# A change to a kernel

A Trainium2 kernel in Tile for eight cores. Each change is traced through the code before it is run; then its result is given, and at the end why.

## The inputs

From the reference program:

~~~python
D_MODEL = 1024
BATCH = 1
SEQ = 512
DEPTH = 2
GRID_W = 64
CTX_LEN = 256
N_MIXERS = 2
N_HEADS = 16
HEAD_DIM = D_MODEL // N_HEADS
NA_KH = 8
NA_KW = 16
SWA_KV_HEADS = 4
SWA_GROUP = N_HEADS // SWA_KV_HEADS
SWA_WINDOW = 128
SWA_BLOCK = 128
D_FF = 4 * D_MODEL
ROPE_BASE = 10000.0
NORM_EPS = 1e-6
NEG_INF = -1e30
N_NA_LAYERS = (DEPTH + 1) // 2
N_SWA_LAYERS = DEPTH // 2
kernel_name = "hybrid_natten_swa_prefix_dit"
_drawn_inputs = setup_float32
def setup_float32(seed: int = 0) -> dict:
    key = jax.random.key(0)
    ks = jax.random.split(key, 24)
    f = jnp.float32
    d = D_MODEL
    kv_w = SWA_KV_HEADS * HEAD_DIM
    def nrm(k, shape, scale):
        return jax.random.normal(k, shape, f) * scale
    return {
        "x": nrm(ks[0], (BATCH, SEQ, d), 1.0),
        "c": nrm(ks[1], (BATCH, d), 1.0),
        "ctx": nrm(ks[2], (BATCH, CTX_LEN, d), 1.0),
        "c_ctx": nrm(ks[3], (d,), 1.0),
        "ada_w": nrm(ks[4], (DEPTH, d, 6 * d), 0.5 * d ** -0.5),
        "ada_b": nrm(ks[5], (DEPTH, 6 * d), 0.02),
        "g_mix": 1.0 + nrm(ks[6], (DEPTH, d), 0.02),
        "g_mlp": 1.0 + nrm(ks[7], (DEPTH, d), 0.02),
        "mlp_w1": nrm(ks[8], (DEPTH, d, D_FF), d ** -0.5),
        "mlp_w2": nrm(ks[9], (DEPTH, D_FF, d), D_FF ** -0.5),
        "na_wqkv": nrm(ks[10], (N_NA_LAYERS, d, 3 * d), d ** -0.5),
        "na_q_gain": 1.0 + nrm(ks[11], (N_NA_LAYERS, HEAD_DIM), 0.02),
        "na_k_gain": 1.0 + nrm(ks[12], (N_NA_LAYERS, HEAD_DIM), 0.02),
        "na_rpb": nrm(ks[13], (N_NA_LAYERS, N_HEADS, 2 * NA_KH - 1, 2 * NA_KW - 1), 0.1),
        "na_wo": nrm(ks[14], (N_NA_LAYERS, d, d), d ** -0.5),
        "swa_wqkv": nrm(ks[15], (N_SWA_LAYERS, d, d + 2 * kv_w), d ** -0.5),
        "swa_q_gain": 1.0 + nrm(ks[16], (N_SWA_LAYERS, HEAD_DIM), 0.02),
        "swa_k_gain": 1.0 + nrm(ks[17], (N_SWA_LAYERS, HEAD_DIM), 0.02),
        "swa_sink": nrm(ks[18], (N_SWA_LAYERS, N_HEADS), 0.5),
        "swa_wo": nrm(ks[19], (N_SWA_LAYERS, d, d), d ** -0.5),
    }
def setup_float32(seed=0):
    import zlib
    import numpy as np
    out = dict(_drawn_inputs(seed))
    spreads = {}
    factors = {'g_mix': 8.0,
     'g_mlp': 4.422,
     'na_q_gain': 8.0,
     'na_k_gain': 8.0,
     'na_rpb': 8.0,
     'swa_q_gain': 8.0,
     'swa_k_gain': 8.0,
     'swa_sink': 8.0}
    for name, (base, spread) in spreads.items():
        noise = np.random.default_rng([zlib.crc32(name.encode()), seed]).standard_normal(out[name].shape)
        drawn = base * np.exp(spread * noise) if base else spread * noise
        out[name] = __import__('jax').numpy.asarray(drawn.astype(out[name].dtype))
    for name, factor in factors.items():
        out[name] = (out[name] * factor).astype(out[name].dtype)
    return out
def setup_inputs():
    return {k: jnp.asarray(v).astype(jnp.bfloat16) for k, v in setup_float32(0).items()}
~~~

## The kernel

This version passes the check below. Parts that the changes do not touch are left out, as marked.

~~~python
import numpy as np
import ml_dtypes
from concourse import mybir
import concourse.bass as bass
BF = mybir.dt.bfloat16
F32 = mybir.dt.float32
FR = mybir.dt.float32r
I32 = mybir.dt.int32
AF = mybir.ActivationFunctionType
ALU = mybir.AluOpType
AX = mybir.AxisListType
G8 = [list(range(8))]
ALL = ("core_a", "core_b", "hbm")
EPS = 1e-6
NEG = -1e30
MAGIC = 1597463007
def input_shard_spec():
    return {
        "c": (None, ALL),
        "c_ctx": (ALL,),
        "ada_w": (None, ALL, None),
        "na_rpb": (None, ALL, None, None),
        "na_wo": (None, None, ALL),
        "swa_wo": (None, None, ALL),
        "swa_sink": (None, ALL),
        "mlp_w1": (None, None, ALL),
        "mlp_w2": (None, ALL, None),
    }
# ... lines 29 to 56 left out
def kernel(tc, ins, outs):
    nc = tc.nc
    V, S, P, T = nc.vector, nc.scalar, nc.gpsimd, nc.tensor
# ... lines 60 to 65 left out
    with ExitStack() as es:
        ET = mybir.EngineType
# ... lines 68 to 73 left out
        def sb(shape, dt, name=None):
            cnt[0] += 1
            return pool.tile(shape, dt, name=name or f"t{cnt[0]}")
        def wk(shape, dt, tag, bufs=2):
            cnt[0] += 1
            return work.tile(shape, dt, name=f"w{cnt[0]}", tag=tag, bufs=bufs)
        def tg(shape, dt, tag):
            cnt[0] += 1
            return pool.tile(shape, dt, name=f"g{cnt[0]}", tag=tag)
        def ps(shape, dt=F32):
            cnt[0] += 1
            return psp.tile(shape, dt, name=f"p{cnt[0]}", tag="ps")
        def psS(dt=F32):
            cnt[0] += 1
            return pss.tile([128, 1024], dt, name=f"s{cnt[0]}", tag="S")
        def after(inst, dep):
            tc.add_manual_dep(inst.ins, dep.ins.name, mybir.DependencyInfo(
                mybir.DependencyClass.Sync, mybir.DependencyReason.DATA), reason="load order")
        def bcast(dst, src, pat, stream, kind="repeat"):
            with tc.collective(replica_groups=G8, shared_outs=[dst], sems=1, stream=stream) as cc:
                (recv,) = cc.sems
                inc = cc.remote_dma_broadcast_einops(dst, src, remote_sem=recv, **{kind: pat})
                return cc.wait_inc(recv, inc, acquire=[dst])
        AGP = "R p f -> S p R f"
        A2AP = "R p S f -> S p R f"
# ... lines 99 to 107 left out
        wq0 = sb([128, 8, 384], BF, "wq0")
# ... lines 109 to 122 left out
        def wq_load(m):
            return nc.sync.dma_start(out=wq0[:, :, m * 128:m * 128 + 128],
                                     in_=ins["na_wqkv"][0].rearrange("(k p) f -> p k f", p=128)[:, :, bass.ds(pid * 128 + m * 1024, 128)])
# ... lines 126 to 156 left out
        X = sb([128, 2, 272], BF, "X")
# ... lines 158 to 170 left out
        def chained(inst):
            after(inst, chain[0])
            chain[0] = inst
        chain[0] = p0g
        chained(nc.sync.dma_start(out=adaw0[:, 2048:4096], in_=ins["ada_w"][0, :, 2048:4096]))
        chained(nc.sync.dma_start(out=adaw0[:, 4096:6144], in_=ins["ada_w"][0, :, 4096:6144]))
        wo, w1, w2 = {}, {}, {}
        def load_layer(i):
            tiles = sb if i == 0 else None
            wo[i] = sb([128, 8, 128], BF)
            w1[i] = sb([128, 8, 512], BF) if i == 0 else tg([128, 8, 512], BF, "whi0")
            w2[i] = sb([128, 4, 1024], BF) if i == 0 else tg([128, 4, 1024], BF, "whi1")
            chained(nc.sync.dma_start(out=wo[i][:], in_=ins["na_wo" if i == 0 else "swa_wo"][0].rearrange("(k p) f -> p k f", p=128)))
            w1v = ins["mlp_w1"][i].rearrange("(k p) f -> p k f", p=128)
            w2v = ins["mlp_w2"][i].rearrange("(k p) f -> p k f", p=128)
            for q in range(2):
                chained(nc.sync.dma_start(out=w1[i][:, q * 4:q * 4 + 4, :], in_=w1v[:, q * 4:q * 4 + 4, :]))
            for q in range(2):
                chained(nc.sync.dma_start(out=w2[i][:, q * 2:q * 2 + 2, :], in_=w2v[:, q * 2:q * 2 + 2, :]))
        load_layer(0)
        uG = {"C": tg([128, 8, 256], BF, "ugC"), "L": tg([128, 8, 512], BF, "ugL")}
        ms0 = {"C": sb([128, 2], F32), "L": sb([128, 4], F32)}
        def x_in(c, key, t0, g, ev):
            pt = psS(BF)
            for e in range(2):
                for j in range(2):
                    T.transpose(pt[:, e * 256 + j * 128:e * 256 + j * 128 + 128], xt[c][:, j, (g * 2 + e) * 128:(g * 2 + e) * 128 + 128], idb)
            dst = uG[key][:, g * 2:g * 2 + 2, t0 * 128:t0 * 128 + 256]
            src = pt[:, 0:512].rearrange("p (e t) -> p e t", e=2)
            if ev is V:
                V.tensor_copy(dst, src)
            else:
                S.copy(dst, src)
        def x_sq(c, key, t0):
            for j in range(2):
                sq = wk([128, 1024], BF, "sq", 1)
                S.activation(sq[:], xt[c][:, j, :], AF.Square, accum_out=ms0[key][:, t0 + j:t0 + j + 1])
        SQ = {}
        def ssq_send(c):
            pq = ps([128, 2])
            for j in range(2):
                T.matmul(pq[:, j:j + 1], SQ[c][:, j * 128:j * 128 + 128], onesc[:], start=True, stop=True)
            own_ = sb([128, 2], F32)
            V.tensor_copy(own_[:], pq[:])
            allq = sb([128, 8, 2], F32)
            bcast(allq[:], own_[:], AGP, "q" + c)
            QQ[c] = allq
        def stats_a(ms, nt, v):
            epsms = sb([128, nt], F32)
            V.tensor_scalar(epsms[:], ms[:], EPS / 1024, EPS * EPS, ALU.mult, ALU.add)
            ln = sb([128, nt], F32)
            S.activation(ln[:], ms[:], AF.Ln, bias=epst[:], scale=1.0 / 1024)
            st2 = sb([128, nt, 2], BF)
            P.memset(st2[:], 0.0)
            S.activation(st2[:, :, v], ln[:], AF.Exp, scale=0.5)
            rstd = sb([128, nt], F32)
            S.activation(rstd[:], ln[:], AF.Exp, scale=-0.5)
            r2 = sb([128, nt], FR)
            S.activation(r2[:], ln[:], AF.Exp, scale=-1.0)
            return dict(nt=nt, rstd=rstd, r2=r2, epsms=epsms, st2=st2)
        def stats_b(st):
            nt = st["nt"]
            pr = psS()
            for j in range(nt):
                T.matmul(pr[0:2, j * 128:j * 128 + 128], st["st2"][:, j, :], idb, start=True, stop=True)
            rows = sb([2, nt * 128], BF)
            S.copy(rows[:], pr[0:2, 0:nt * 128])
            st["rows"] = rows
        def st_a(c):
            ms = sb([128, 2], F32)
            V.tensor_reduce(ms[:], QQ[c][:].rearrange("p r j -> p j r"), AX.X, ALU.add)
            ST[c] = stats_a(ms, 2, VV[c])
        def st_b(c):
            stats_b(ST[c])
        QQ, ST = {}, {}
        VV = {"C": 1, "A": 0, "B": 0}
        sx = {}
        for g in range(4):
            x_in("C", "C", 0, g, V)
        x_sq("C", "C", 0)
        vps = psS(BF)
        T.transpose(vps[:, 0:24], vecA[:], idb[0:24, 0:24])
        vA = sb([128, 24], F32, "vA")
        V.tensor_copy(vA[:], vps[:, 0:24])
        mod0 = sb([128, 2, 8, 2], F32, "mod0")
        V.tensor_reduce(mod0[:].rearrange("p j s v -> p (j s v)"), part0G[:].rearrange("p r f -> p f r"), AX.X, ALU.add)
        V.tensor_tensor(mod0[:], mod0[:], vA[:, 0:16].rearrange("p (j s) -> p j s", j=2).unsqueeze(3).to_broadcast([128, 2, 8, 2]), ALU.add)
        a0 = sb([128, 8, 2], F32, "a0")
        V.scalar_tensor_tensor(a0[:], mod0[:, 1], 1.0, vA[:, 16:24].unsqueeze(2).to_broadcast([128, 8, 2]), ALU.add, ALU.mult)
        sh0 = sb([128, 8, 2], BF, "sh0")
        V.tensor_copy(sh0[:], mod0[:, 0])
        def brow(shG, w, width):
            pb = psS()
            for k in range(8):
                T.matmul(pb[0:2, 0:width], shG[:, k, :], w[:, k, :], start=(k == 0), stop=(k == 7))
            r = sb([2, width], BF)
            S.copy(r[:], pb[0:2, 0:width])
            return r
        whi, wlo = {}, {}
        def fold(v):
            whi[v] = tg([128, 8, 384], BF, f"whi{v}")
            wlo[v] = tg([128, 8, 256], BF, f"wlo{v}")
            for k in range(8):
                if v == 1 and k % 2 == 0:
                    S.activation(whi[v][:, k, :], wq0[:, k, :], AF.Copy, scale=a0[:, k, v:v + 1])
                else:
                    V.tensor_scalar(whi[v][:, k, :], wq0[:, k, :], a0[:, k, v:v + 1], None, ALU.mult)
        def fold_lo(v):
            for k in range(8):
                V.scalar_tensor_tensor(wlo[v][:, k, :], wq0[:, k, 0:256], a0[:, k, v:v + 1], whi[v][:, k, 0:256], ALU.mult, ALU.subtract)
        fold(1)
        fold_lo(1)
        fold(0)
        own = {}
        def own_mods(layer, adaw, js, stream):
            nm = len(js)
            pmS = psS()
            pm = pmS[:, 0:32 * nm].rearrange("p (s m v) -> p s m v", s=8, m=nm)
            for s in range(8):
                for mi, j in enumerate(js):
                    c0 = j * 1024 + s * 128
                    T.matmul(pm[:, s, mi, :], adaw[:, c0:c0 + 128], s4[:], start=True, stop=True)
            part = sb([128, 8, nm * 2], F32)
            V.tensor_reduce(part[:].rearrange("p s (m v) -> p s m v", v=2), pm.rearrange("p s m (e v) -> p s m v e", e=2), AX.X, ALU.add)
            rec = sb([128, 8, nm * 2], F32)
            bcast(rec[:], part[:], A2AP, stream, kind="rearrange")
            return rec
        def own_mods2(layer, rec, js):
            vT = vBT[:]
            nm = len(js)
            md = sb([128, nm, 2], F32)
            V.tensor_reduce(md[:].rearrange("p m v -> p (m v)"), rec[:].rearrange("p r f -> p f r"), AX.X, ALU.add)
            V.tensor_tensor(md[:], md[:], vT[:, layer * 6 + js[0]:layer * 6 + js[-1] + 1].unsqueeze(2).to_broadcast([128, nm, 2]), ALU.add)
            for mi, j in enumerate(js):
                own[layer, j] = md[:, mi, :]
        def amul(layer, j, grow):
            a = sb([128, 2], F32)
            V.tensor_scalar(a[:], own[layer, j], 1.0, vBT[:, grow - 24:grow - 23], ALU.add, ALU.mult)
            return a
        def gather_sh(lst, stream):
            n = len(lst)
            s_ = sb([128, n, 2], F32)
            for i, (l, j) in enumerate(lst):
                V.tensor_copy(s_[:, i, :], own[l, j])
            g = sb([128, 8, n * 2], F32)
            bcast(g[:], s_[:].rearrange("p n v -> p (n v)"), AGP, stream)
            return g
        def gather_sh2(g, n):
            res = []
            for i in range(n):
                b = sb([128, 8, 2], BF)
                V.tensor_copy(b[:], g[:, :, i * 2:i * 2 + 2])
                res.append(b)
            return res
        gqk = sb([128, 1], F32, "gqk")
        vBT = sb([128, 18], F32, "vBT")
        def vec_t():
            vps = psS(BF)
            T.transpose(vps[:, 0:18], vec[:], idb[0:18, 0:18])
            V.tensor_copy(vBT[:], vps[:, 0:18])
            V.scalar_tensor_tensor(gqk[:], vBT[:, 16:17], 0.125, vBT[:, 17:18], ALU.mult, ALU.mult)
        qT = {"C": sb([128, 256], FR, "qTC"), "L": tg([128, 512], FR, "qTL")}
        kT = {"C": tg([128, 256], FR, "kTC"), "L": tg([128, 512], FR, "kTL")}
        Vt = {("C", j): sb([128, 128], BF) for j in range(2)}
        Vt.update({("L", j): sb([128, 128], BF) for j in range(4)})
        Vs = [sb([128, 128], BF) for _ in range(3)]
        def qkv0_hi(c, v, tiles, zs, ks):
            for k in ks:
                for z, j in zip(zs, tiles):
                    T.matmul(z[:], uG[c][:, k, j * 128:j * 128 + 128], whi[v][:, k, :], start=(k == 0), stop=False)
        def qkv0_lo(c, v, tiles, zs, ks):
            for k in ks:
                for z, j in zip(zs, tiles):
                    T.matmul(z[:, 0:256], uG[c][:, k, j * 128:j * 128 + 128], wlo[v][:, k, :], start=False, stop=False)
        def qkv0_b(c, zs, tiles):
            st = sx[c]
            for i, j in enumerate(tiles):
                T.matmul(zs[i][:], st["rows"][:, j * 128:j * 128 + 128], b0[:], start=False, stop=True)
        def qkv0_fin(c, zs, tiles):
            st = sx[c]
            nt = len(tiles)
            ss = wk([128, nt, 4], F32, f"ss{nt}")
            ln = wk([128, nt, 4], F32, f"ln{nt}")
            rq = wk([128, nt * 4], F32, f"rq{nt}")
            for i, j in enumerate(tiles):
                sq = wk([128, 256], F32, "qsq")
                S.activation(sq[:], zs[i][:, 0:256], AF.Square)
                V.tensor_reduce(ss[:, i, :], sq[:].rearrange("p (h d) -> p h d", h=4), AX.X, ALU.add)
            for i, j in enumerate(tiles):
                S.activation(ln[:, i, :], ss[:, i, :], AF.Ln, bias=st["epsms"][:, j:j + 1], scale=1.0 / 64)
            S.activation(rq[:], ln[:].rearrange("p a b -> p (a b)"), AF.Exp, scale=-0.5)
            for i, j in enumerate(tiles):
                S.activation(Vt[c, j][:], zs[i][:, 256:384], AF.Copy, scale=st["rstd"][:, j:j + 1])
            qns = []
            for i, j in enumerate(tiles):
                qn = wk([128, 256], FR, "qn", 4)
                qns.append(qn)
                V.tensor_tensor(qn[:].rearrange("p (h d) -> p h d", h=4), zs[i][:, 0:256].rearrange("p (h d) -> p h d", h=4),
                                rq[:, i * 4:i * 4 + 4].unsqueeze(2).to_broadcast([128, 4, 64]), ALU.mult)
            return qns
        def qkv0_tr(c, qns, tiles):
            for qn, j in zip(qns, tiles):
                pt = psS()
                T.matmul(pt[:, 0:128], qn[:, 0:128], idr[:], start=True, stop=True)
                T.matmul(pt[:, 128:256], qn[:, 128:256], idr[:], start=True, stop=True)
                tok = slice(j * 128, j * 128 + 128)
                S.activation(qT[c][:, tok], pt[:, 0:128], AF.Copy, scale=gqk[:])
                V.tensor_copy(kT[c][:, tok], pt[:, 128:256])
        ucnt = [0]
        class Unit:
            def __init__(self, smm, n, vts, po, hh, post):
                self.smm, self.n, self.vts, self.po, self.hh, self.post = smm, n, vts, po, hh, post
                self.i = ucnt[0]
                ucnt[0] += 1
            def s(self):
                self.sp = psS()
                self.smm(self.sp)
            def mx(self):
                self.nm = wk([128, 1], F32, "nm", 4)
                V.reduce_max(self.nm[:], self.sp[:, 0:self.n], AX.X, negate=True)
                self.pr = wk([128, 641], BF, "pr", 3)
                self.l = wk([128, 1], F32, "l", 4)
                S.activation(self.pr[:, 0:self.n], self.sp[:, 0:self.n], AF.Exp, bias=self.nm[:], accum_out=self.l[:])
            def norm(self):
                w = len(self.vts) * 128
                V.reciprocal(self.l[:], self.l[:])
                self.pn = wk([128, 640], BF, "pn", 3)
                V.tensor_scalar(self.pn[:, 0:w], self.pr[:, 0:w], self.l[:], None, ALU.mult)
            def tr(self):
                w = len(self.vts) * 128
                tp = ps([128, w], BF)
                for t in range(len(self.vts)):
                    T.transpose(tp[:, t * 128:t * 128 + 128], self.pn[:, t * 128:t * 128 + 128], idb)
                self.PT = wk([128, 640], BF, "PT", 3)
                if self.i % 2:
                    S.copy(self.PT[:, 0:w], tp[:])
                else:
                    V.tensor_copy(self.PT[:, 0:w], tp[:])
            def pv(self):
                hh = self.hh
                if hh == 0:
                    self.po.append(ps([128, 128]))
                po = self.po[0]
                for t, vt in enumerate(self.vts):
                    T.matmul(po[hh * 64:hh * 64 + 64, :], vt, self.PT[:, t * 128:t * 128 + 128], start=(t == 0), stop=(t == len(self.vts) - 1))
                if self.post:
                    self.post(po)
        def run_units(us, fills):
            n = len(us)
            us[0].s()
            for i in range(n + 2):
                if i + 1 < n:
                    us[i + 1].s()
                if i < n:
                    us[i].mx()
                if 0 <= i - 2 < n:
                    us[i - 2].pv()
                if 0 <= i - 1 < n:
                    us[i - 1].norm()
                    us[i - 1].tr()
                for f in fills.get(i, ()):
                    f()
        oT = {c: sb([128, 256], BF, "oT" + c) for c in "CAB"}
        oG = {}
        def ag_o(c):
            oG[c] = tg([128, 8, 256], BF, "re" + c)
            bcast(oG[c][:], oT[c][:], AGP, c)
        def ev_o(c, b, last):
            def f(po):
                V.tensor_copy(oT[c][:, b * 128:b * 128 + 128], po[:])
                if last:
                    ag_o(c)
            return f
        def units_ctx():
            us = []
            for b in range(2):
                po = []
                for hh in range(2):
                    hs = slice(hh * 64, hh * 64 + 64)
                    def smm(sp, hs=hs, b=b):
                        T.matmul(sp[:, 0:256], qT["C"][hs, b * 128:b * 128 + 128], kT["C"][hs, :], start=True, stop=True)
                    us.append(Unit(smm, 256, [Vt["C", j][:, hs] for j in range(2)], po, hh, ev_o("C", b, b == 1) if hh else None))
            return us
        def units_lat():
            us = []
            for b in range(4):
                w0 = (0, 64, 192, 256)[b]
                vl = ((Vt["L", 0], Vt["L", 1]), (Vs[0], Vs[1]), (Vs[1], Vs[2]), (Vt["L", 2], Vt["L", 3]))[b]
                po = []
                for hh in range(2):
                    hs = slice(hh * 64, hh * 64 + 64)
                    def smm(sp, hs=hs, b=b, hh=hh, w0=w0):
                        q = qT["L"][hs, b * 128:b * 128 + 128]
                        T.matmul(sp[:, 0:256], rev, Bt[:, hh, (0, 1, 1, 2)[b], :], start=True, stop=False)
                        T.matmul(sp[:, 0:256], q, kT["L"][hs, w0:w0 + 256], start=False, stop=True)
                        T.matmul(sp[:, 256:512], q, kT["C"][hs, :], start=True, stop=True)
                    us.append(Unit(smm, 512, [t[:, hs] for t in (*vl, Vt["C", 0], Vt["C", 1])], po, hh,
                                   ev_o("AB"[b // 2], b % 2, b % 2 == 1) if hh else None))
            return us
        zC = [ps([128, 384]) for _ in range(2)]
        qkv0_hi("C", 1, (0, 1), zC, range(8))
        for g in range(4):
            qkv0_lo("C", 1, (0, 1), zC, (2 * g, 2 * g + 1))
            x_in("A", "L", 0, g, S)
        sx["C"] = stats_a(ms0["C"], 2, 1)
        stats_b(sx["C"])
        b0 = brow(sh0, wq0, 384)
        fold_lo(0)
        zA = [ps([128, 384]) for _ in range(2)]
        for g in range(4):
            qkv0_hi("L", 0, (0, 1), zA, (2 * g, 2 * g + 1))
            if g == 0:
                qkv0_b("C", zC, (0, 1))
                x_sq("A", "L", 0)
            x_in("B", "L", 2, g, V)
        x_sq("B", "L", 2)
        qnC = qkv0_fin("C", zC, (0, 1))
        xTo = {"C": sb([128, 256], BF, "xTC"), "L": sb([128, 512], BF, "xTL")}
        P.dma_start(out=xTo["C"][:].unsqueeze(1), in_=uG["C"][:, bass.ds(ppid, 1), :])
        P.dma_start(out=xTo["L"][:].unsqueeze(1), in_=uG["L"][:, bass.ds(ppid, 1), :])
        qkv0_lo("L", 0, (0, 1), zA, range(8))
        sx["L"] = stats_a(ms0["L"], 4, 0)
        vec_t()
        qkv0_tr("C", qnC, (0, 1))
        stats_b(sx["L"])
        qkv0_b("L", zA, (0, 1))
        qnA = qkv0_fin("L", zA, (0, 1))
        zB = [ps([128, 384]) for _ in range(2)]
        HB = lambda ks: (lambda: qkv0_hi("L", 0, (2, 3), zB, ks))
        LB = lambda ks: (lambda: qkv0_lo("L", 0, (2, 3), zB, ks))
        QB = {}
        def fin_b():
            qkv0_b("L", zB, (2, 3))
            qkv0_tr("L", qnA, (0, 1))
            QB["q"] = qkv0_fin("L", zB, (2, 3))
        def mods_0():
            QB["rec"] = own_mods(0, adaw0, [2, 3, 4, 5], "m")
        Bt = sb([128, 2, 3, 256], BF, "Bt")
        for hh in range(2):
            for t, base in ((0, 16), (1, 8), (2, 0)):
                xv = bass.AP(X[:].tensor, X[:, hh, base:base + 1].offset, [list(X[:].ap[0]), [1, 32], [31, 8]])
                P.tensor_tensor(Bt[:, hh, t, :].rearrange("p (k r) -> p k r", r=8), xv,
                                big[:, 512 + t * 256:768 + t * 256].rearrange("p (k r) -> p k r", r=8), ALU.add)
        a_mlp0, g0, sh_m0 = [None], [None], [None]
        def mods0_a():
            own_mods2(0, QB["rec"], [2, 3, 4, 5])
            a_mlp0[0] = amul(0, 4, 38)
            g0[0] = gather_sh([(0, 3)], "m")
        def mods0_b():
            sh_m0[0] = gather_sh2(g0[0], 1)[0]
        run_units(units_ctx(), {
            0: [HB(range(0, 4))],
            1: [HB(range(4, 8)), LB(range(0, 2))],
            2: [LB(range(2, 8))],
            3: [fin_b, mods_0],
            5: [lambda: qkv0_tr("L", QB["q"], (2, 3))],
        })
        for i, s in enumerate((64, 192, 320)):
            a, b = s // 128, s // 128 + 1
            P.tensor_copy(Vs[i][0:64, :], Vt["L", a][64:128, :])
            P.tensor_copy(Vs[i][64:128, :], Vt["L", b][0:64, :])
        hin = {"C": xTo["C"][:], "A": xTo["L"][:, 0:256], "B": xTo["L"][:, 256:512]}
        H, HID, PART, REC, T2 = {}, {}, {}, {}, {}
        def send_u(c, hn, a, v, n=256):
            u = tg([128, n], BF, "us" + c)
            S.activation(u[:], hn, AF.Copy, scale=a[:, v:v + 1])
            g = tg([128, 8, n], BF, "ug" + c)
            bcast(g[:], u[:], AGP, c)
            uG[c] = g
            SQ[c] = wk([128, 256], BF, "sqs", 3)
            S.activation(SQ[c][:], hn, AF.Square)
        def wo_u(c, layer, a):
            v = VV[c]
            py = ps([128, 256])
            for r in range(8):
                T.matmul(py[:], wo[layer][:, r, :], oG[c][:, r, :], start=(r == 0), stop=(r == 7))
            hn = sb([128, 256], F32)
            V.scalar_tensor_tensor(hn[:], py[:], own[layer, 2][:, v:v + 1], hin[c], ALU.mult, ALU.add)
            H[c] = hn
            send_u(c, hn[:], a, v)
        PZ = {}
        def mlp1_k(c, layer, ms):
            for m in ms:
                pz = ps([128, 256])
                PZ[c, m] = pz
                ms_ = slice(m * 128, m * 128 + 128)
                for k in range(8):
                    T.matmul(pz[:], w1[layer][:, k, ms_], uG[c][:, k, :], start=(k == 0), stop=False)
        def mlp1_b(c, layer, brows, ms):
            if c not in HID or HID[c][1] != layer:
                HID[c] = (tg([128, 4, 256], BF, "hi" + c), layer)
            hid = HID[c][0]
            for m in ms:
                pz = PZ[c, m]
                T.matmul(pz[:], brows[:, m * 128:m * 128 + 128], ST[c]["rows"][:], start=False, stop=True)
                rl = wk([128, 256], F32, "rl", 3)
                S.activation(rl[:], pz[:], AF.Relu)
                V.tensor_tensor(hid[:, m, :], rl[:], rl[:], ALU.mult)
        def mlp1(c, layer, brows, ms):
            mlp1_k(c, layer, ms)
            mlp1_b(c, layer, brows, ms)
        def mlp2(c, layer, s2s):
            hid = HID[c][0]
            if 0 in s2s:
                PART[c] = tg([128, 8, 256], BF, "ug" + c)
            part = PART[c]
            for s2 in s2s:
                pz = ps([128, 512])
                for e in range(2):
                    s_ = s2 * 2 + e
                    for m in range(4):
                        T.matmul(pz[:, e * 256:e * 256 + 256], w2[layer][:, m, s_ * 128:s_ * 128 + 128], hid[:, m, :], start=(m == 0), stop=(m == 3))
                dst = part[:, s2 * 2:s2 * 2 + 2, :].rearrange("p s f -> p (s f)")
                if s2 % 2:
                    V.tensor_copy(dst, pz[:])
                else:
                    S.copy(dst, pz[:])
        def a2a(c, layer):
            rec = tg([128, 8, 256], BF, "re" + c)
            bcast(rec[:], PART[c][:], A2AP, c, kind="rearrange")
            REC[c] = rec
            pr2 = psS()
            for j in range(2):
                T.matmul(pr2[:, j * 128:j * 128 + 128], ST[c]["r2"][:, j:j + 1].to_broadcast([128, 128]), idr[:], start=True, stop=True)
            t2 = tg([128, 256], F32, "t2" + c)
            S.activation(t2[:], pr2[:, 0:256], AF.Copy, scale=own[layer, 5][:, VV[c]:VV[c] + 1])
            T2[c] = t2
        def red(c):
            py = ps([128, 256])
            for r in range(8):
                T.matmul(py[:], idb, REC[c][:, r, :], start=(r == 0), stop=(r == 7))
            tmp = wk([128, 256], F32, "rt", 3)
            V.tensor_tensor(tmp[:], py[:], T2[c][:], ALU.mult)
            return tmp
        bm = {}
        def bm0():
            bm[0] = brow(sh_m0[0], w1[0], 512)
        run_units(units_lat(), {
            1: [mods0_a],
            2: [mods0_b, lambda: wo_u("C", 0, a_mlp0[0])],
            3: [bm0],
            4: [lambda: ssq_send("C")],
            5: [lambda: mlp1_k("C", 0, (0,))],
            6: [lambda: mlp1_k("C", 0, (1,))],
            7: [lambda: st_a("C"), lambda: st_b("C"), lambda: mlp1_b("C", 0, bm[0], (0, 1))],
            8: [lambda: mlp1("C", 0, bm[0], (2,)), lambda: wo_u("A", 0, a_mlp0[0])],
            9: [lambda: mlp1("C", 0, bm[0], (3,)), lambda: ssq_send("A")],
        })
        a_mlp0 = a_mlp0[0]
        adaw1 = tg([128, 6144], BF, "adaw")
        wq1 = tg([128, 8, 256], BF, "wlo1")
        for q in range(3):
            chained(nc.sync.dma_start(out=adaw1[:, q * 2048:q * 2048 + 2048], in_=ins["ada_w"][1, :, q * 2048:q * 2048 + 2048]))
        wv = ins["swa_wqkv"][0].rearrange("(k p) f -> p k f", p=128)
        chained(nc.sync.dma_start(out=wq1[:, :, 0:128], in_=wv[:, :, bass.ds(pid * 128, 128)]))
        nc.sync.dma_start(out=wq1[:, :, 128:192], in_=wv[:, :, bass.ds((pid // 2) * 64 + 1024, 64)])
        nc.sync.dma_start(out=wq1[:, :, 192:256], in_=wv[:, :, bass.ds((pid // 2) * 64 + 1280, 64)])
        load_layer(1)
        mlp2("C", 0, (0, 1))
        st_a("A")
        mlp2("C", 0, (2, 3))
        a2a("C", 0)
        wo_u("B", 0, a_mlp0)
        st_b("A")
        mlp1("A", 0, bm[0], (0, 1))
        ssq_send("B")
        mlp1("A", 0, bm[0], (2, 3))
        gbq = sb([128, 2, 64], F32, "gbq")
        P.tensor_scalar(gbq[:, 0, :], gb[:, 0, :], 0.125, None, ALU.mult)
        P.tensor_copy(gbq[:, 1, :], gb[:, 1, :])
        rA = sb([128, 4, 3, 64], F32, "rA")
        rB = sb([128, 4, 3, 64], F32, "rB")
        gsw = gbq[:].rearrange("p g (a s f) -> p g a s f", a=2, s=2)
        for j in range(4):
            for h_ in range(3):
                P.tensor_tensor(rA[:, j, h_], gbq[:, h_ // 2], rope[:, 0, j], ALU.mult)
                for s_ in range(2):
                    P.tensor_tensor(rB[:, j, h_].rearrange("p (a s f) -> p a s f", a=2, s=2)[:, :, s_, :],
                                    gsw[:, h_ // 2, :, 1 - s_, :],
                                    rope[:, 1, j].rearrange("p (a s f) -> p a s f", a=2, s=2)[:, :, s_, :], ALU.mult)
        h1 = sb([128, 512], F32, "h1")
        h1v = h1[:].rearrange("p (r c) -> p r c", r=8)
        def h_next(c, ci):
            t_ = red(c)
            hn = wk([128, 256], F32, "hn1")
            V.tensor_tensor(hn[:], t_[:], H[c][:], ALU.add)
            send_u(c, hn[:], a_mix1, 0)
            P.tensor_copy(h1v[:, :, ci * 32:ci * 32 + 32], hn[:].rearrange("p (c r) -> p r c", r=8))
        mlp2("A", 0, (0, 1))
        st_a("B")
        tC = red("C")
        hC = sb([128, 256], F32, "hC1")
        V.tensor_tensor(hC[:], tC[:], H["C"][:], ALU.add)
        rec1 = own_mods(1, adaw1, [0, 1, 2, 3, 4, 5], "m")
        mlp2("A", 0, (2, 3))
        a2a("A", 0)
        st_b("B")
        mlp1("B", 0, bm[0], (0, 1))
        own_mods2(1, rec1, [0, 1, 2, 3, 4, 5])
        a_mix1 = amul(1, 1, 37)
        a_mlp1 = amul(1, 4, 39)
        g1 = gather_sh([(1, 0), (1, 3)], "m")
        send_u("C", hC[:], a_mix1, 1)
        mlp1("B", 0, bm[0], (2, 3))
        ssq_send("C")
        h_next("A", 0)
        sh_q1, sh_m1 = gather_sh2(g1, 2)
        b_q1 = brow(sh_q1, wq1, 256)
        mlp2("B", 0, (0, 1))
        st_a("C")
        ssq_send("A")
        mlp2("B", 0, (2, 3))
        a2a("B", 0)
        q1T = tg([128, 512], FR, "qTL")
        k1T = tg([128, 512], FR, "kTL")
        v1T = sb([64, 512], BF, "v1T")
        kcT = tg([128, 256], FR, "kTC")
        V1 = sb([128, 4, 64], BF, "V1")
        Vc = [sb([128, 64], BF) for _ in range(2)]
        ZC, FC = [], {}
        def qkv1c_mm():
            for j in range(2):
                z = ps([128, 128])
                ZC.append(z)
                tok = slice(j * 128, j * 128 + 128)
                for k in range(8):
                    T.matmul(z[:], uG["C"][:, k, tok], wq1[:, k, 128:256], start=(k == 0), stop=False)
                T.matmul(z[:], ST["C"]["rows"][:, tok], b_q1[:, 128:256], start=False, stop=True)
        def qkv1c_fin():
            stC = ST["C"]
            ssc = wk([128, 2], F32, "ssc")
            rq = wk([128, 2], F32, "rqc")
            for j in range(2):
                sq = wk([128, 64], F32, "csq")
                S.activation(sq[:], ZC[j][:, 0:64], AF.Square, accum_out=ssc[:, j:j + 1])
            for j in range(2):
                S.activation(ssc[:, j:j + 1], ssc[:, j:j + 1], AF.Ln, bias=stC["epsms"][:, j:j + 1], scale=1.0 / 64)
            S.activation(rq[:], ssc[:], AF.Exp, scale=-0.5)
            for j in range(2):
                S.activation(Vc[j][:], ZC[j][:, 64:128], AF.Copy, scale=stC["rstd"][:, j:j + 1])
            kns = []
            for j in range(2):
                kn = wk([128, 2, 64], FR, "kn")
                V.scalar_tensor_tensor(kn[:], ZC[j][:, 0:64].unsqueeze(1).to_broadcast([128, 2, 64]), rq[:, j:j + 1],
                                       gbq[:, 1, :].unsqueeze(1).to_broadcast([128, 2, 64]), ALU.mult, ALU.mult)
                kns.append(kn)
            FC["kn"] = kns
        def qkv1c_tr():
            pt = psS()
            for j in range(2):
                T.matmul(pt[:, j * 128:j * 128 + 128], FC["kn"][j][:].rearrange("p a d -> p (a d)"), idr[:], start=True, stop=True)
            V.tensor_copy(kcT[:], pt[:, 0:256])
        ZS, FQ = {}, {}
        def qkv1_mm(c):
            ZS[c] = []
            for j in range(2):
                z = ps([128, 256])
                ZS[c].append(z)
                tok = slice(j * 128, j * 128 + 128)
                for k in range(8):
                    T.matmul(z[:], uG[c][:, k, tok], wq1[:, k, :], start=(k == 0), stop=False)
        def qkv1_fin(c, ci):
            st, zs = ST[c], ZS[c]
            ss = wk([128, 2, 3], F32, "ss1")
            ln = wk([128, 2, 3], F32, "ln1")
            rq = wk([128, 6], F32, "rq1")
            vvs, qks = [], []
            for j in range(2):
                z = zs[j]
                T.matmul(z[:], st["rows"][:, j * 128:j * 128 + 128], b_q1[:], start=False, stop=True)
                sq = wk([128, 192], F32, "qsq1")
                S.activation(sq[:], z[:, 0:192], AF.Square)
                V.tensor_reduce(ss[:, j, :], sq[:].rearrange("p (h d) -> p h d", h=3), AX.X, ALU.add)
            for j in range(2):
                S.activation(ln[:, j, :], ss[:, j, :], AF.Ln, bias=st["epsms"][:, j:j + 1], scale=1.0 / 64)
            S.activation(rq[:], ln[:].rearrange("p a b -> p (a b)"), AF.Exp, scale=-0.5)
            for j in range(2):
                vv = wk([128, 64], BF, "vv", 4)
                S.activation(vv[:], zs[j][:, 192:256], AF.Copy, scale=st["rstd"][:, j:j + 1])
                vvs.append(vv)
            sw = lambda ap, s_: ap.rearrange("p h (a s f) -> p (h a) s f", a=2, s=2)[:, :, s_, :]
            qns, t1s, t2s = [], [], []
            for j in range(2):
                jj = ci * 2 + j
                qn = wk([128, 3, 64], F32, "qn1")
                V.tensor_tensor(qn[:], zs[j][:, 0:192].rearrange("p (h d) -> p h d", h=3),
                                rq[:, j * 3:j * 3 + 3].unsqueeze(2).to_broadcast([128, 3, 64]), ALU.mult)
                t2 = wk([128, 3, 64], F32, "rt2")
                for s_ in range(2):
                    P.tensor_tensor(sw(t2[:], s_), sw(qn[:], 1 - s_), sw(rB[:, jj], s_), ALU.mult)
                qns.append(qn)
                t2s.append(t2)
            for j in range(2):
                t1 = wk([128, 3, 64], F32, "rt1")
                V.tensor_tensor(t1[:], qns[j][:], rA[:, ci * 2 + j], ALU.mult)
                t1s.append(t1)
            for j in range(2):
                qk = wk([128, 4, 64], FR, "qk1")
                t1, t2 = t1s[j], t2s[j]
                V.tensor_tensor(qk[:, 0:2], t1[:, 0:2], t2[:, 0:2], ALU.add)
                V.tensor_tensor(qk[:, 2:4], t1[:, 2:3].to_broadcast([128, 2, 64]), t2[:, 2:3].to_broadcast([128, 2, 64]), ALU.add)
                qks.append(qk)
            FQ[c] = (qks, vvs)
        def qkv1_tr(c, ci):
            qks, vvs = FQ[c]
            pt = psS()
            pv_ = psS(BF)
            for j in range(2):
                qkf = qks[j][:].rearrange("p a d -> p (a d)")
                T.matmul(pt[:, j * 128:j * 128 + 128], qkf[:, 0:128], idr[:], start=True, stop=True)
                T.matmul(pt[:, 512 + j * 128:512 + j * 128 + 128], qkf[:, 128:256], idr[:], start=True, stop=True)
                T.transpose(pv_[0:64, j * 128:j * 128 + 128], vvs[j][:], idb)
            nat = lambda ap: ap.rearrange("p (r c) -> p r c", r=8)[:, :, ci * 32:ci * 32 + 32]
            src = lambda ap: ap.rearrange("p (c r) -> p r c", r=8)
            S.copy(nat(q1T[:]), src(pt[:, 0:256]))
            V.tensor_copy(nat(k1T[:]), src(pt[:, 512:768]))
            S.copy(nat(v1T[:]), src(pv_[0:64, 0:256]))
        st_b("C")
        qkv1c_mm()
        qkv1_mm("A")
        qkv1c_fin()
        h_next("B", 1)
        st_a("A")
        st_b("A")
        qkv1c_tr()
        qkv1_fin("A", 0)
        ssq_send("B")
        b_m1 = brow(sh_m1, w1[1], 512)
        qkv1_mm("B")
        qkv1_tr("A", 0)
        st_a("B")
        st_b("B")
        qkv1_fin("B", 1)
        qkv1_tr("B", 1)
        pt = ps([128, 4, 64], BF)
        for t in range(4):
            T.transpose(pt[:, t, :], v1T[:, t * 128:t * 128 + 128], idb[0:64, 0:64])
        V.tensor_copy(V1[:], pt[:])
        hin = {"A": h1[:, 0:256], "B": h1[:, 256:512]}
        oT = {"A": sb([128, 256], BF, "o1A"), "B": sb([128, 256], BF, "o1B")}
        def units1(js):
            us = []
            for j in js:
                lo, hi = max(0, j - 1), min(3, j + 1)
                w = (hi - lo + 1) * 128
                po = []
                for hh in range(2):
                    hs = slice(hh * 64, hh * 64 + 64)
                    def smm(sp, hs=hs, j=j, hh=hh, lo=lo, hi=hi, w=w):
                        q = q1T[hs, j * 128:j * 128 + 128]
                        T.matmul(sp[:, 0:w], q, k1T[hs, lo * 128:hi * 128 + 128], start=True, stop=False)
                        if j > 0:
                            T.matmul(sp[:, 0:128], idb, mlo, start=False, stop=(j == 3))
                        if j < 3:
                            T.matmul(sp[:, w - 128:w], idb, mup, start=False, stop=True)
                        if w == 384:
                            T.matmul(sp[:, 384:512], q, kcT[hs, 0:128], start=True, stop=True)
                            T.matmul(sp[:, 512:640], q, kcT[hs, 128:256], start=True, stop=True)
                        else:
                            T.matmul(sp[:, w:w + 256], q, kcT[hs, :], start=True, stop=True)
                        T.matmul(sp[:, w + 256:w + 257], onesr[:], sinkr[:, hh:hh + 1], start=True, stop=True)
                    vts = [V1[:, t, :] for t in range(lo, hi + 1)] + [Vc[0][:], Vc[1][:]]
                    us.append(Unit(smm, w + 257, vts, po, hh, ev_o("AB"[j // 2], j % 2, j % 2 == 1) if hh else None))
            return us
        run_units(units1((0, 1, 2, 3)), {
            7: [lambda: wo_u("A", 1, a_mlp1)],
            9: [lambda: ssq_send("A")],
        })
        mlp1_k("A", 1, (0, 1))
        st_a("A")
        st_b("A")
        mlp1_b("A", 1, b_m1, (0, 1))
        wo_u("B", 1, a_mlp1)
        mlp1("A", 1, b_m1, (2, 3))
        ssq_send("B")
        mlp2("A", 1, (0, 1))
        st_a("B")
        mlp2("A", 1, (2, 3))
        a2a("A", 1)
        st_b("B")
        mlp1("B", 1, b_m1, (0, 1))
        mlp1("B", 1, b_m1, (2, 3))
        def final(c, ci):
            t_ = red(c)
            hf = sb([128, 256], BF)
            V.tensor_tensor(hf[:], t_[:], H[c][:], ALU.add)
            pt = ps([128, 256], BF)
            for j in range(2):
                T.transpose(pt[:, j * 128:j * 128 + 128], hf[:, j * 128:j * 128 + 128], idb)
            fin = sb([128, 2, 128], BF)
            V.tensor_copy(fin[:].rearrange("p j f -> p (j f)"), pt[:])
            fg = tg([128, 2, 8, 128], BF, ("wlo0", "ugC")[ci])
            bcast(fg[:], fin[:], "R p j f -> S p j R f", c)
            nc.sync.dma_start(out=out[0, ci * 256:ci * 256 + 256, :].rearrange("(j p) f -> p j f", p=128),
                              in_=fg[:].rearrange("p j r f -> p j (r f)"))
# ... lines 866 to 871 left out
~~~

## The check

Each version is built for the chip and then run in the instruction-level simulator with its race detector on. The run must end, and the outputs must be finite and agree with the reference within bounds. A version can fail by a data race, a semaphore race, a deadlock, NaN or inf, wrong values, a read of memory that it has not written, or a refusal by the build. The simulator fills memory that was never written with NaN and refuses most reads of bytes that still belong to an earlier tile. Tile gives a tile its slot at its first write; tiles of one tag take their slots in the order in which the code first writes them, while other ready work may be reordered; a deadlock over slots is found when the kernel is built. The race detector takes semaphore waits and drains, with what follows from them, as order. Queue order serves between TensorE's matmuls and transposes, except in the row-tile case below; on another engine it does not order a compute instruction's write after an earlier compute instruction's read, whatever the distance. It also counts as data races, when nothing orders them, two engines on one PSUM bank and 32-partition quadrant, reads included; two matmuls from different row tiles of one tiling mode into one bank and quadrant; and two Pool instructions in which different Q7 cores both read or both write the same 16 partitions, the cores being counted from each operand's start partition. A wait on an engine's compute instruction covers its earlier compute instructions. Most reads of SBUF or PSUM bytes last written under another tensor's name are refused, padding included.

## Change 1, to the kernel above

~~~diff
--- before.py
+++ after.py
@@ -210,11 +210,13 @@
             pq = ps([128, 2])
             for j in range(2):
                 T.matmul(pq[:, j:j + 1], SQ[c][:, j * 128:j * 128 + 128], onesc[:], start=True, stop=True)
-            own_ = sb([128, 2], F32)
-            V.tensor_copy(own_[:], pq[:])
-            allq = sb([128, 8, 2], F32)
-            bcast(allq[:], own_[:], AGP, "q" + c)
-            QQ[c] = allq
+            def post():
+                own_ = sb([128, 2], F32)
+                V.tensor_copy(own_[:], pq[:])
+                allq = sb([128, 8, 2], F32)
+                bcast(allq[:], own_[:], AGP, "q" + c)
+                QQ[c] = allq
+            return post
         def stats_a(ms, nt, v):
             epsms = sb([128, nt], F32)
             V.tensor_scalar(epsms[:], ms[:], EPS / 1024, EPS * EPS, ALU.mult, ALU.add)
@@ -234,14 +236,14 @@
             for j in range(nt):
                 T.matmul(pr[0:2, j * 128:j * 128 + 128], st["st2"][:, j, :], idb, start=True, stop=True)
             rows = sb([2, nt * 128], BF)
-            S.copy(rows[:], pr[0:2, 0:nt * 128])
             st["rows"] = rows
+            return lambda: S.copy(rows[:], pr[0:2, 0:nt * 128])
         def st_a(c):
             ms = sb([128, 2], F32)
             V.tensor_reduce(ms[:], QQ[c][:].rearrange("p r j -> p j r"), AX.X, ALU.add)
             ST[c] = stats_a(ms, 2, VV[c])
         def st_b(c):
-            stats_b(ST[c])
+            return stats_b(ST[c])
         QQ, ST = {}, {}
         VV = {"C": 1, "A": 0, "B": 0}
         sx = {}
@@ -264,8 +266,11 @@
             for k in range(8):
                 T.matmul(pb[0:2, 0:width], shG[:, k, :], w[:, k, :], start=(k == 0), stop=(k == 7))
             r = sb([2, width], BF)
-            S.copy(r[:], pb[0:2, 0:width])
-            return r
+            return r, lambda: S.copy(r[:], pb[0:2, 0:width])
+        def do(f):
+            p = f()
+            if p:
+                p()
         whi, wlo = {}, {}
         def fold(v):
             whi[v] = tg([128, 8, 384], BF, f"whi{v}")
@@ -413,11 +418,10 @@
                 po = self.po[0]
                 for t, vt in enumerate(self.vts):
                     T.matmul(po[hh * 64:hh * 64 + 64, :], vt, self.PT[:, t * 128:t * 128 + 128], start=(t == 0), stop=(t == len(self.vts) - 1))
-                if self.post:
-                    self.post(po)
         def run_units(us, fills):
             n = len(us)
             us[0].s()
+            later = []
             for i in range(n + 2):
                 if i + 1 < n:
                     us[i + 1].s()
@@ -428,8 +432,14 @@
                 if 0 <= i - 1 < n:
                     us[i - 1].norm()
                     us[i - 1].tr()
-                for f in fills.get(i, ()):
-                    f()
+                if 0 <= i - 2 < n and us[i - 2].post:
+                    us[i - 2].post(us[i - 2].po[0])
+                nxt = [f() for f in fills.get(i, ())]
+                for p in later:
+                    p()
+                later = [p for p in nxt if p]
+            for p in later:
+                p()
         oT = {c: sb([128, 256], BF, "oT" + c) for c in "CAB"}
         oG = {}
         def ag_o(c):
@@ -473,8 +483,9 @@
             qkv0_lo("C", 1, (0, 1), zC, (2 * g, 2 * g + 1))
             x_in("A", "L", 0, g, S)
         sx["C"] = stats_a(ms0["C"], 2, 1)
-        stats_b(sx["C"])
-        b0 = brow(sh0, wq0, 384)
+        do(lambda: stats_b(sx["C"]))
+        b0, cp = brow(sh0, wq0, 384)
+        cp()
         fold_lo(0)
         zA = [ps([128, 384]) for _ in range(2)]
         for g in range(4):
@@ -492,7 +503,7 @@
         sx["L"] = stats_a(ms0["L"], 4, 0)
         vec_t()
         qkv0_tr("C", qnC, (0, 1))
-        stats_b(sx["L"])
+        do(lambda: stats_b(sx["L"]))
         qkv0_b("L", zA, (0, 1))
         qnA = qkv0_fin("L", zA, (0, 1))
         zB = [ps([128, 384]) for _ in range(2)]
@@ -544,10 +555,12 @@
             py = ps([128, 256])
             for r in range(8):
                 T.matmul(py[:], wo[layer][:, r, :], oG[c][:, r, :], start=(r == 0), stop=(r == 7))
-            hn = sb([128, 256], F32)
-            V.scalar_tensor_tensor(hn[:], py[:], own[layer, 2][:, v:v + 1], hin[c], ALU.mult, ALU.add)
-            H[c] = hn
-            send_u(c, hn[:], a, v)
+            def post():
+                hn = sb([128, 256], F32)
+                V.scalar_tensor_tensor(hn[:], py[:], own[layer, 2][:, v:v + 1], hin[c], ALU.mult, ALU.add)
+                H[c] = hn
+                send_u(c, hn[:], a, v)
+            return post
         PZ = {}
         def mlp1_k(c, layer, ms):
             for m in ms:
@@ -561,14 +574,16 @@
                 HID[c] = (tg([128, 4, 256], BF, "hi" + c), layer)
             hid = HID[c][0]
             for m in ms:
-                pz = PZ[c, m]
-                T.matmul(pz[:], brows[:, m * 128:m * 128 + 128], ST[c]["rows"][:], start=False, stop=True)
-                rl = wk([128, 256], F32, "rl", 3)
-                S.activation(rl[:], pz[:], AF.Relu)
-                V.tensor_tensor(hid[:, m, :], rl[:], rl[:], ALU.mult)
+                T.matmul(PZ[c, m][:], brows[:, m * 128:m * 128 + 128], ST[c]["rows"][:], start=False, stop=True)
+            def post():
+                for m in ms:
+                    rl = wk([128, 256], F32, "rl", 3)
+                    S.activation(rl[:], PZ[c, m][:], AF.Relu)
+                    V.tensor_tensor(hid[:, m, :], rl[:], rl[:], ALU.mult)
+            return post
         def mlp1(c, layer, brows, ms):
             mlp1_k(c, layer, ms)
-            mlp1_b(c, layer, brows, ms)
+            return mlp1_b(c, layer, brows, ms)
         def mlp2(c, layer, s2s):
             hid = HID[c][0]
             if 0 in s2s:
@@ -604,17 +619,18 @@
             return tmp
         bm = {}
         def bm0():
-            bm[0] = brow(sh_m0[0], w1[0], 512)
+            bm[0], cp = brow(sh_m0[0], w1[0], 512)
+            return cp
         run_units(units_lat(), {
             1: [mods0_a],
             2: [mods0_b, lambda: wo_u("C", 0, a_mlp0[0])],
             3: [bm0],
             4: [lambda: ssq_send("C")],
             5: [lambda: mlp1_k("C", 0, (0,))],
-            6: [lambda: mlp1_k("C", 0, (1,))],
-            7: [lambda: st_a("C"), lambda: st_b("C"), lambda: mlp1_b("C", 0, bm[0], (0, 1))],
-            8: [lambda: mlp1("C", 0, bm[0], (2,)), lambda: wo_u("A", 0, a_mlp0[0])],
-            9: [lambda: mlp1("C", 0, bm[0], (3,)), lambda: ssq_send("A")],
+            6: [lambda: st_a("C"), lambda: mlp1_k("C", 0, (1,))],
+            7: [lambda: st_b("C")],
+            8: [lambda: mlp1_b("C", 0, bm[0], (0, 1)), lambda: mlp1("C", 0, bm[0], (2,))],
+            9: [lambda: mlp1("C", 0, bm[0], (3,)), lambda: wo_u("A", 0, a_mlp0[0])],
         })
         a_mlp0 = a_mlp0[0]
         adaw1 = tg([128, 6144], BF, "adaw")
@@ -627,14 +643,15 @@
         nc.sync.dma_start(out=wq1[:, :, 192:256], in_=wv[:, :, bass.ds((pid // 2) * 64 + 1280, 64)])
         load_layer(1)
         mlp2("C", 0, (0, 1))
-        st_a("A")
+        do(lambda: ssq_send("A"))
         mlp2("C", 0, (2, 3))
         a2a("C", 0)
-        wo_u("B", 0, a_mlp0)
-        st_b("A")
-        mlp1("A", 0, bm[0], (0, 1))
-        ssq_send("B")
-        mlp1("A", 0, bm[0], (2, 3))
+        do(lambda: wo_u("B", 0, a_mlp0))
+        st_a("A")
+        do(lambda: st_b("A"))
+        do(lambda: mlp1("A", 0, bm[0], (0, 1)))
+        do(lambda: ssq_send("B"))
+        do(lambda: mlp1("A", 0, bm[0], (2, 3)))
         gbq = sb([128, 2, 64], F32, "gbq")
         P.tensor_scalar(gbq[:, 0, :], gb[:, 0, :], 0.125, None, ALU.mult)
         P.tensor_copy(gbq[:, 1, :], gb[:, 1, :])
@@ -664,21 +681,22 @@
         rec1 = own_mods(1, adaw1, [0, 1, 2, 3, 4, 5], "m")
         mlp2("A", 0, (2, 3))
         a2a("A", 0)
-        st_b("B")
-        mlp1("B", 0, bm[0], (0, 1))
+        do(lambda: st_b("B"))
+        do(lambda: mlp1("B", 0, bm[0], (0, 1)))
         own_mods2(1, rec1, [0, 1, 2, 3, 4, 5])
         a_mix1 = amul(1, 1, 37)
         a_mlp1 = amul(1, 4, 39)
         g1 = gather_sh([(1, 0), (1, 3)], "m")
         send_u("C", hC[:], a_mix1, 1)
-        mlp1("B", 0, bm[0], (2, 3))
-        ssq_send("C")
+        do(lambda: mlp1("B", 0, bm[0], (2, 3)))
+        do(lambda: ssq_send("C"))
         h_next("A", 0)
         sh_q1, sh_m1 = gather_sh2(g1, 2)
-        b_q1 = brow(sh_q1, wq1, 256)
+        b_q1, cp = brow(sh_q1, wq1, 256)
+        cp()
         mlp2("B", 0, (0, 1))
         st_a("C")
-        ssq_send("A")
+        do(lambda: ssq_send("A"))
         mlp2("B", 0, (2, 3))
         a2a("B", 0)
         q1T = tg([128, 512], FR, "qTL")
@@ -785,21 +803,22 @@
             S.copy(nat(q1T[:]), src(pt[:, 0:256]))
             V.tensor_copy(nat(k1T[:]), src(pt[:, 512:768]))
             S.copy(nat(v1T[:]), src(pv_[0:64, 0:256]))
-        st_b("C")
+        do(lambda: st_b("C"))
         qkv1c_mm()
         qkv1_mm("A")
         qkv1c_fin()
         h_next("B", 1)
         st_a("A")
-        st_b("A")
+        do(lambda: st_b("A"))
         qkv1c_tr()
         qkv1_fin("A", 0)
-        ssq_send("B")
-        b_m1 = brow(sh_m1, w1[1], 512)
+        do(lambda: ssq_send("B"))
+        b_m1, cp = brow(sh_m1, w1[1], 512)
+        cp()
         qkv1_mm("B")
         qkv1_tr("A", 0)
         st_a("B")
-        st_b("B")
+        do(lambda: st_b("B"))
         qkv1_fin("B", 1)
         qkv1_tr("B", 1)
         pt = ps([128, 4, 64], BF)
@@ -838,18 +857,18 @@
         })
         mlp1_k("A", 1, (0, 1))
         st_a("A")
-        st_b("A")
-        mlp1_b("A", 1, b_m1, (0, 1))
-        wo_u("B", 1, a_mlp1)
-        mlp1("A", 1, b_m1, (2, 3))
-        ssq_send("B")
+        do(lambda: st_b("A"))
+        do(lambda: mlp1_b("A", 1, b_m1, (0, 1)))
+        do(lambda: wo_u("B", 1, a_mlp1))
+        do(lambda: mlp1("A", 1, b_m1, (2, 3)))
+        do(lambda: ssq_send("B"))
         mlp2("A", 1, (0, 1))
         st_a("B")
         mlp2("A", 1, (2, 3))
         a2a("A", 1)
-        st_b("B")
-        mlp1("B", 1, b_m1, (0, 1))
-        mlp1("B", 1, b_m1, (2, 3))
+        do(lambda: st_b("B"))
+        do(lambda: mlp1("B", 1, b_m1, (0, 1)))
+        do(lambda: mlp1("B", 1, b_m1, (2, 3)))
         def final(c, ci):
             t_ = red(c)
             hf = sb([128, 256], BF)
~~~

### Trace

1. The hunks in order.
 - `ssq_send`: the matmuls into `pq` (tag "ps") stay. The copy to `own_`, the broadcast and `QQ[c] = allq` move into a returned `post`.
 - `stats_b`: the matmuls into `pr` (tag "S") stay and `st["rows"] = rows` is set at once. The `S.copy(rows[:], ...)` that fills the [2, nt*128] bf16 tile is returned as a lambda. `st_b` passes it on.
 - `brow`: returns `r` together with a lambda that fills it. `do(f)` calls f and then its post.
 - `Unit.pv`: no longer calls `post`. `run_units` calls it after `tr` of the next unit, and holds the fills' posts in `later` for one iteration.
 - Startup calls: `do(...)` or `cp()` at once.
 - `wo_u`: the evacuation of `py`, `H[c]` and `send_u` move into `post`.
 - `mlp1_b`: the bias matmuls come first, with relu and square in a `post`; `mlp1` returns it.
 - `bm0` returns cp. The `units_lat` fills are moved: st_a to 6, st_b alone at 7, mlp1_b to 8, wo_u "A" to 9; ssq_send "A" goes after the run.
 - The remaining calls outside `run_units` that return a post are wrapped in `do`, or, for `brow`, followed by `cp()` at once. Semaphore code, pool tags and shapes are unchanged.

2. Timing rule of the new `run_units`. The lines are `nxt = [f() for f in fills.get(i, ())]`, then `for p in later: p()`, then `later = [p for p in nxt if p]`. A post returned by a fill of iteration i is therefore traced at the end of iteration i+1, after that iteration's own fills. A fill that needs the post's result must sit at i+2 or later. Each consumer is measured against this.

3. Context run, n = 4, i from 0 to 5. Its fills call `qkv0_hi`, `qkv0_lo`, `fin_b`, `mods_0` and `qkv0_tr`, all of which return None, so `later` stays empty. Unit posts: unit 1 (hh = 1) has its po filled by both `pv` calls at i = 2 and i = 3, and its post comes at i = 3 after `tr` of unit 2. Unit 3 posts at i = 5 and `ag_o("C")` follows. `po` is a shared list, so `us[i - 2].po[0]` is the same tile the matmuls wrote. This closes.

4. Latent run, n = 8, i from 0 to 9, first trips. Fill 2 runs `wo_u("C")`; its post is traced at the end of 3, setting `H["C"]`, `uG["C"]` and `SQ["C"]`. Fill 4 reads `SQ["C"]` in `ssq_send`: 4 is two after 2, so it is in time. Fill 5 reads `uG["C"]`, also after the end of 3.

5. Middle trips. Fill 3's `bm0` stores the tile in `bm[0]`, and its copy is traced at the end of 4. The first use is fill 8, so the row is written by then. Fill 4's ssq post is traced at the end of 5 and sets `QQ["C"]`; fill 6 runs `st_a("C")`, which reads it. The order holds, and `ST["C"]` exists from fill 6 on.

6. Does fill 8 find `rows` written? Fill 7 is `st_b("C")`: it traces two matmuls into `pr`, makes a fresh `rows = sb([2, nt * 128], BF)`, sets `st["rows"]`, and returns the copy. At the end of 7, `later` holds only what fill 6 returned, which is nothing; then `later = [copy]`. Iteration 8 first evaluates its fills: `mlp1_b("C", 0, bm[0], (0, 1))` traces `T.matmul(PZ[c, m][:], brows[...], ST[c]["rows"][:], start=False, stop=True)` for m = 0 and 1, and `mlp1(... (2,))` does so for m = 2. Only then does `for p in later` trace `S.copy(rows[:], pr[0:2, 0:256])`. Three matmuls precede the sole write of their moving operand.

7. Could anything else have written those bytes, or could dependency tracking turn the order round? `rows` is a new name from `sb` on each call of `stats_b`, and its only writer is that lambda. Dependencies come from traced access order, so the later copy is a write after a read and is kept behind the matmuls. A reordering scheduler cannot move it ahead. The matmuls thus read a tile with no contents, and with a slot given only at first write, no place either. The m = 3 matmul in fill 9 comes after the copy and is sound; m = 0, 1 and 2 are not.

8. How would that show? If the read reaches the simulator, its bytes are never written, or still belong to an earlier tile: both are a refused or NaN read of unwritten memory. A NaN in `PZ` would follow from it rather than precede it. The builder may instead stop on a tile read before its write, or fail to place it; which it does is not determined by the printed code.

9. Last trips. At the end of 9 the `mlp1_b` and m = 2 posts run relu into `hid`; after the loop come the m = 3 post and wo_u "A"'s post. `PZ` keys ("C", 0) to ("C", 3) are distinct, so late lookup finds the right tiles. `ssq_send("A")` after the run reads `SQ["A"]`, set by then, and `st_a("A")` comes after its post.

10. Could the longer hold on "ps" tiles lock the slots? The pool's buffer count is in the left-out lines. With four slots for trial: C0, C1, po and tp at i = 8; C2 takes tp's slot after the `PT` copy; C3 takes po's after the unit post at i = 9; wo_u "A"'s `py` then needs the C0 relu, which does not depend on `py`. No cycle arises in that trial.

11. Final-layer run: fill 7 `wo_u("A", 1, ...)` posts at the end of 8 and fill 9 `ssq_send("A")` reads `SQ["A"]`, two iterations apart. Its post runs after the loop, ahead of `st_a("A")`. Calls through `do` keep each copy before its use, `do(lambda: st_b("A"))` before `mlp1_b` included. These close.

12. Weighing. Every deferred result has its consumer two iterations on except `rows` of "C", whose consumer is one on. That fault is in trace order, so it is met on every schedule. The forecast is a read of never-written memory at the bias matmuls of fill 8, with a build-time stop on the same read as the less likely form.

Verdict before the run: it reads memory that it has not written, or goes out of bounds (chance of passing: 3 in 100).

### Result

The version read memory that it had not written, or went out of bounds.

~~~text
concourse.bass_interp.WorkerFailure: Worker process crashed during simulation: 1 (exit code 1), 2 (exit code 1), 3 (exit code 1), 4 (exit code 1), 5 (exit code 1), 6 (exit code 1), 7 (exit code 1), 8 (exit code 1)
Worker 1 raised RuntimeError: Attempt to read data for sbuf tensor t244_1016 (id: 183) accessed memory that's uninitialized
(The other workers' errors are in this exception's `raised`, and on stderr.)
~~~

## Trying a fix

Step 6 found it. The message names sbuf tensor t244_1016, likely `rows` of "C", whose t prefix is that of unnamed `sb` tiles. Fill 7 is one iteration too late for the delayed copy; `st_b("C")` belongs in fill 6 behind `st_a("C")`, which keeps the copy deferred.

~~~diff
--- before.py
+++ after.py
@@ -628,6 +628,5 @@
             4: [lambda: ssq_send("C")],
             5: [lambda: mlp1_k("C", 0, (0,))],
-            6: [lambda: st_a("C"), lambda: mlp1_k("C", 0, (1,))],
-            7: [lambda: st_b("C")],
+            6: [lambda: st_a("C"), lambda: mlp1_k("C", 0, (1,)), lambda: st_b("C")],
             8: [lambda: mlp1_b("C", 0, bm[0], (0, 1)), lambda: mlp1("C", 0, bm[0], (2,))],
             9: [lambda: mlp1("C", 0, bm[0], (3,)), lambda: wo_u("A", 0, a_mlp0[0])],
~~~

The copy of `rows` is now traced at the end of iteration 7, ahead of all bias matmuls of fills 8 and 9. `st_a("C")` still precedes `st_b("C")`. The tile `pr` takes its "S" slot after the last score tile of the run, and its copy needs no later slot, so no cycle appears. The remaining risk is a fault behind the first one in the moved broadcasts or held "ps" tiles; the other consumers all sit two iterations on. Chance of passing: 88 in 100.

The patched version passed the check.

The run confirms that one more iteration between `st_b("C")` and fill 8 is enough, and, since the patch moves that call alone, that the tensor in the message was `rows` of "C"; the patched version was not run on a chip. The patch cures the fault and keeps the copy deferred, but traces `pr`'s matmuls an iteration nearer `st_a("C")` and leaves fill 7 empty. Moving fill 8's bias matmuls to fill 9 would also put them behind the copy, but this was not run. "the other consumers all sit two iterations on" is false: `bm[0]`, from fill 3, is first used in fill 8.

## Why change 1 failed

The deciding rule is that memory must be written before it is read. It comes from the check above, and Tile's dependencies follow traced access order, so a copy traced behind its readers is held behind them. Before change 1, `stats_b` made the copy at once, and fill 7 traced `st_b("C")` ahead of `mlp1_b`.

A chip would be harmed too (not run): the code shows the bias row `bm[0]` being multiplied by bytes of `rows` that the copy had not yet filled, giving wrong `hid` values.

The trace in hindsight. The deciding step is 6, with the rule of step 2.

Step 12 is false in "Every deferred result has its consumer two iterations on except `rows`": `bm[0]` breaks it as well, with its first use five iterations on.

Step 10 rested on the left-out pool lines and a trial of four slots. The result settles its doubt: the build gave a program that simulated, so no slot deadlock was found, and the patched version passed too. Step 8's doubt is settled as well: the builder did not stop on the read, and the simulator did. Step 7's "no place either" went too far: the build did give the read an address, and the message reports only that the memory there was uninitialized.

To carry over. When evacuating copies are deferred into posts, check, for each tile whose handle is published at once, that the post which writes it is traced before the first instruction that reads it, counting where in the iteration posts and fills run.
